# A change to a kernel

A Trainium2 kernel in raw Bass. Each change is traced through the code before it is run; then its result is given, and at the end why.

## The inputs

From the reference program:

~~~python
D_MODEL = 1024
BATCH = 1
SEQ = 512
DEPTH = 2
DEC_BATCH = 8
DEC_SEQ = 1
PAST_LEN = 1024
PAGE_SIZE = 128
DN_HEADS = 4
DN_DK = 128
DN_DV = 128
DN_CONV = 4
DN_CHUNK = 64
DA_HEADS = 4
DA_DH = 64
DA_DV = 2 * DA_DH
FFN_DIM = ((8 * D_MODEL // 3 + 127) // 128) * 128
PLE_DIM = 256
Q_BLOCK = 128
RMS_EPS = 1e-6
DN_QK = DN_HEADS * DN_DK
DN_V = DN_HEADS * DN_DV
DN_CONV_CH = 2 * DN_QK + DN_V
DA_QK = DA_HEADS * 2 * DA_DH
DA_V = DA_HEADS * DA_DV
IN_WIDTHS = (DN_CONV_CH, DN_V, DN_HEADS, DN_HEADS, DA_QK, DA_QK, DA_V, D_MODEL, D_MODEL)
D_IN = DN_CONV_CH + DN_V + 2 * DN_HEADS + 2 * DA_QK + DA_V + 2 * D_MODEL
kernel_name = "hybrid_deltanet_diffattn_macaron_step"
~~~

The reference program's inputs, by name, type and shape:

~~~text
x_prompt: float32 [1, 512, 1024]
x_sample: float32 [8, 1, 1024]
cache_k: float32 [2, 80, 128, 4, 128]
cache_v: float32 [2, 80, 128, 4, 128]
state_delta: float32 [2, 8, 4, 128, 128]
state_conv: float32 [2, 8, 3, 1536]
page_table: int32 [8, 8]
p_prompt: float32 [2, 1, 512, 256]
p_sample: float32 [2, 8, 1, 256]
norm_ffn1: float32 [2, 1024]
ffn1_w1: float32 [2, 1024, 2816]
ffn1_w3: float32 [2, 1024, 2816]
ffn1_w2: float32 [2, 2816, 1024]
norm_mix: float32 [2, 1024]
w_in: float32 [2, 1024, 5640]
dn_conv_w: float32 [2, 4, 1536]
dn_a_log: float32 [2, 4]
dn_dt_bias: float32 [2, 4]
dn_norm: float32 [2, 128]
da_lambda_q1: float32 [2, 64]
da_lambda_k1: float32 [2, 64]
da_lambda_q2: float32 [2, 64]
da_lambda_k2: float32 [2, 64]
da_norm: float32 [2, 128]
w_a: float32 [2, 512, 1024]
w_b: float32 [2, 512, 1024]
w_o: float32 [2, 1024, 1024]
norm_ffn2: float32 [2, 1024]
ffn2_w1: float32 [2, 1024, 2816]
ffn2_w3: float32 [2, 1024, 2816]
ffn2_w2: float32 [2, 2816, 1024]
norm_ple: float32 [2, 1024]
w_ple_gate: float32 [2, 1024, 1024]
w_ple: float32 [2, 256, 1024]
norm_final: float32 [1024]
~~~

## The kernel

This version passes the check below. Parts that the changes do not touch are left out, as marked.

~~~python
import math
from contextlib import ExitStack
import numpy as np
import concourse.bass as bass
from concourse import mybir
ALU = mybir.AluOpType
ACT = mybir.ActivationFunctionType
AXX = mybir.AxisListType.X
F32 = mybir.dt.float32
R32 = mybir.dt.float32r
I32 = mybir.dt.int32
P = 128
D = 1024
KD = D // P
SEQ = 512
NSEQ = 8
T = SEQ + NSEQ
HT = T // 2
DEPTH = 2
H = 4
# ... lines 21 to 24 left out
NPAGE = 8
PAST = PAGE * NPAGE
# ... lines 27 to 38 left out
C_ID, C_ONE, C_SLOPE, C_LI, C_OML, C_EPS, C_FOLD, NCC = 0, 128, 256, 260, 262, 264, 266, 274
# ... lines 40 to 43 left out
CH = 64
LV = 6
M_UPC, M_INC, M_GT, M_UP, M_BD, M_HALF, M_ML = 0, 64, 128, 256, 384, 512, 768
M_I64 = M_ML + CH * LV
M_DIST = M_I64 + CH
# ... lines 49 to 55 left out
NCM = M_SM + 4
# ... lines 57 to 69 left out
def mixer_constants():
    c = np.zeros((P, NCM), np.float32)
    i, j = np.arange(P)[:, None], np.arange(P)[None, :]
    same = i // CH == j // CH
    r, x = np.arange(P)[:, None] % CH, np.arange(CH)[None, :]
    c[:, M_UPC:M_UPC + CH] = r <= x
    c[:, M_INC:M_INC + CH] = r <= x
# ... lines 77 to 79 left out
    c[:CH, M_HALF:M_HALF + P] = 1.0
    c[CH:, M_HALF + P:M_HALF + 2 * P] = 1.0
    for l in range(LV):
        c[:, M_ML + CH * l:M_ML + CH * (l + 1)] = (x >> (l + 1) == r >> (l + 1)) & (x >> l & 1 == 1) & (r >> l & 1 == 0)
    c[:, M_I64:M_I64 + CH] = r == x
# ... lines 85 to 107 left out
    def at(self, step, layer, i=0):
        n = len(self.steps)
        return layer * (self.iters * n) + i * n + (self.bias + self.steps.index(step) + 1)
    def on(self, step, layer):
        self.count = self.count + 1
        assert self.at(step, layer) == self.bias + self.count, (step, layer, self.count)
        return self.sem
# ... lines 115 to 117 left out
def hybrid_trunk(nc, A, O):
    ctx = ExitStack()
    with ctx:
        base = [(nc.sbuf_base + 31) // 32 * 32]
        def at(name, shape, dt, offset):
            return nc.alloc_sbuf_tensor_at(name, shape, dt, offset=offset)
        def size(shape):
            return (int(np.prod(shape[1:])) * 4 + 31) // 32 * 32
        class Region:
            def __init__(self, start):
                self.at = start
            def sb(self, name, shape, dt=F32):
                t = at(name, shape, dt, self.at)
                self.at += size(shape)
# ... lines 132 to 145 left out
        CC = sb("CC", [P, NCC])
# ... lines 147 to 152 left out
        pages = sb("pages", [1, NSEQ * NPAGE], I32)
# ... lines 154 to 169 left out
        CM = mix.sb("CM", [P, NCM])
# ... lines 171 to 205 left out
        Ui, NT = d.sb("Ui", G2), d.sb("NT", G2)
        NTl = d.sb("NTl", [P, 2, 2, SEQ])
# ... lines 208 to 210 left out
        Pz = at("Pz", [P, NPAGE, 288], F32, scr_at + 4096)
        x0 = Region(raw_at)
        st1 = x0.sb("st1", [P, 4, SEQ])
        Tm, W = x0.sb("Tm", G2), x0.sb("W", G2)
# ... lines 215 to 243 left out
        pg = at("pg", [P, 2, 2, T], F32, g_at)
# ... lines 245 to 247 left out
        ps = ctx.enter_context(nc.psum_tensor("ps", [P, 8, 512], F32))
        ident = CC[:, C_ID:C_ID + P]
# ... lines 250 to 275 left out
        outs = sem("outs")
# ... lines 277 to 286 left out
        levels = range(1, LV)
# ... lines 288 to 307 left out
        l_dve = track("l_dve", "n0 n1", 4)
        def per(steps, *of):
            return " ".join(f"{n}{g}" for g in of for n in steps.split())
        lv = " ".join(f"w{l}0 w{l}1 t{l}0 u{l}0 t{l}1 u{l}1" for l in levels[:-1])
        d_pe = track("d_pe", "e0 qk0 x00 x01 kt0 vt0 kt1 vt1 e1 qk1 x10 x11 kt2 vt2 kt3 vt3 u00 t00 u01 t01 "
                     + lv + " w50 w51 u50 u51 kc0 kc1 vn0 ds0 " + " ".join(f"vn{n}" + (f" o{n // 2 - 1}" if n % 2 == 0 else "") + f" ds{n}" for n in range(1, 8)) + " o3")
        d_dve = track("d_dve", "z0 lb0 at0 nt0 qd00 z1 qd01 ke0 kd0 ke1 kd1 lb1 at1 nt1 qd10 qd11 ke2 kd2 ke3 kd3 t00 t01 "
                      + " ".join(f"t{l}0 t{l}1" for l in levels[:-1]) + " kc0 kc1 " + " ".join(f"vn{n} s{n} sd{n}" for n in range(7)) + " vn7 s7")
        d_act = track("d_act", "l0 x00 x01 vt0 vt1 l1 x10 x11 vt2 vt3 u00 u01 "
                      + " ".join(f"w{l}0 w{l}1 u{l}0 u{l}1" for l in levels) + " o0 o1 o2 o3")
        d_pool = track("d_pool", " ".join(f"m{l}0 m{l}1" for l in range(LV)))
        s_pe = track("s_pe", " ".join(f"r{b} t{b} o{b}0 o{b}1 o{b}2 o{b}3" for b in range(2)))
        s_dve = track("s_dve", "cols " + " ".join(f"u{b} x{b} m{b} o{b}0 o{b}1 o{b}2 o{b}3" for b in range(2)))
        s_pool = track("s_pool", "a0 a1")
        q_pe = track("q_pe", " ".join(f"k{j}" for j in range(3)) + " own k3 " + " ".join(f"k{j}" for j in range(4, 16)) + " p " + " ".join(f"v{j}" for j in range(16)) + " so")
        q_dve = track("q_dve", "qz own k0 max c pz o")
        q_act = track("q_act", "exp os")
        q_pool = track("q_pool", "qz pz")
        NI = 4 * H
        def item(i):
            return f"{i // 4}{i % 4}"
        def stage(i, turned, tok, now, out):
            return ((f" {out}{(i - 6) // 4}" if i >= 6 and i % 4 == 2 else "") + (f" {turned}{item(i - 2)}" if i > 1 else "")
                    + (f" {tok}{i // 4}" if i < NI and i % 4 == 1 and i > 1 else "") + (f" {now}{item(i)}" if i < NI else ""))
        a_pe = track("a_pe", "vt0" + "".join(stage(i, "at", "vt", "score", "out") for i in range(NI + 2)) + " out3")
        a_dve = track("a_dve", " ".join((f"attn{item(i - 1)} " if i else "") + (f"max{item(i)}" if i < NI else "") for i in range(NI + 1)))
        a_act = track("a_act", "vt0" + "".join(stage(i, "at", "vt", "exp", "out") for i in range(NI + 2)) + " out3")
        a_pool = track("a_pool", " ".join(f"b{h}" for h in range(H)))
        n_act = track("n_act", " ".join(f"rt{k - 1} sq{k} yh{k - 1}" if k else "sq0" for k in range(8)) + " rt7 yh7")
        n_pe = track("n_pe", " ".join(f"sum{k}" for k in range(8)))
        n_dve = track("n_dve", " ".join(f"y{k} yl{k}" for k in range(8)))
        g_act = track("g_act", " ".join(f"s{n}" for n in range(8)) + " h0 h1 h2 h3")
        g_dve = track("g_dve", "m0 l0 m1 l1 m2 l2 m3 l3")
        p_act = track("p_act", "hi")
        p_dve = track("p_dve", "lo")
        e_act = track("e_act", "s", 4)
        e_dve = track("e_dve", "x", 4)
        block = ctx.enter_context(nc.Block())
        def cache_pages(sp_, cache, L, t):
            s, half = (t % NSEQ, t // NSEQ) if t < 16 else ((t - 16) // 2, t % 2)
            for g in range(4):
                pg = sp_.value_load(pages[0:1, s * NPAGE + half * 4 + g:s * NPAGE + half * 4 + g + 1],
                                    min_val=0, max_val=A["cache_v"].shape[1] - 1)
                sp_.dma_start(kb[t % 4][:, g, :], cache[L, bass.ds(pg, 1)].rearrange("o p c -> p (o c)")
                              ).then_inc(k_load[t % 4], 16)
        def cache_ready(eng, L, t):
            eng.wait_ge(k_load[t % 4], (L * 8 + t // 4 + 1) * 64)
        @block.sync
        def _(sp_):
            def load(L, n, p, src, cols=2048):
                sp_.wait_ge(split_done, L * NB + (n + 1))
                half = cols // 2
                for a0 in (0, half):
                    sp_.dma_start(raw[:, p, a0:a0 + half], src[:, a0:a0 + half]).then_inc(raw_ready[p], 16)
            def dyn(w, L, i):
                return w[L, bass.ds(i, 1)].rearrange("o p c -> p (o c)")
            def ffn(L, nb, up, down, first=0):
                with sp_.Fori(first, KF // 2) as i:
                    for p in range(2):
                        load(L, nb + 2 * i + p, p, dyn(up, L, 2 * i + p))
                with sp_.Fori(0, KD) as i:
                    for hf in range(2):
                        load(L, nb + KF + 2 * i + hf, hf, dyn(down, L, 2 * i + hf), cols=11 * P)
            def seq(L, n0, n1):
                for n in range(n0, n1):
                    load(L, n, n % 2, A["w_in"][L, n - B_IN])
            def state_load(L, b):
                sp_.dma_start(st[b][:, :, :], A["state_delta"][L, 4 * b:4 * b + 4].rearrange("s h k v -> k s h v")
                              ).then_inc(st_load[b], 16)
            def state_store(L, b):
                sp_.wait_ge(s_dve.sem, s_dve.at(f"o{b}3", L))
                sp_.dma_start(O["delta_sample"][L, 4 * b:4 * b + 4].rearrange("s h k v -> k s h v"), st[b][:, :, :]
                              ).then_inc(st_out[b], 16)
            def x_in(n):
                sp_.dma_start(X[:, 2 * n:2 * n + 2, :], A["x"][:, 2 * n:2 * n + 2, :]).then_inc(x_load[n], 16)
            load(0, 0, 0, A["ffn1_up"][0, 0])
            sp_.dma_start(par[:, :], A["par"][:, 0:G_LAM]).then_inc(par_load, 16)
            x_in(0)
            for n in range(1, 4):
                x_in(n)
            sp_.dma_start(CC[:, :], A["const_core"]).then_inc(loads, 16)
            load(0, 1, 1, A["ffn1_up"][0, 1])
            sp_.dma_start(lrow[:, :], A["par"][:, G_LAM:NG]).then_inc(late_loads, 16)
            sp_.dma_start(pages[:, :], A["page_table"].rearrange("(o s) g -> o (s g)", o=1)).then_inc(late_loads, 16)
            for L in range(DEPTH):
                ffn(L, 0, A["ffn1_up"], A["ffn1_down"], first=1)
                seq(L, B_IN, B_IN + 2)
                sp_.wait_ge(evac, L * NE + (FREE + 30))
                sp_.dma_start(CM[:, :], A["const_mix"]).then_inc(cm_load, 16)
                sp_.dma_start(scin[:, :, :], A["state_conv"][L]).then_inc(sc_load, 16)
                sp_.dma_start(wba[:, :, :], A["w_ba"][L]).then_inc(ba_load, 16)
                seq(L, B_IN + 2, B_IN + 10)
                sp_.wait_ge(t_dve.sem, t_dve.at("csam", L))
                sp_.wait_ge(sc_load, L * 16 + 16)
                sp_.dma_start(O["conv_tail"][L], rawtail[:, :, :]).then_inc(tail_out, 16)
                sp_.dma_start(O["conv_old"][L], scin[:, :, 8:24]).then_inc(tail_out, 16)
                seq(L, B_IN + 10, B_IN + 14)
                sp_.wait_ge(evac, L * NE + 42 + FREE)
                sp_.dma_start(O["kv"][L], U[:, U_K:U_K + 2 * H, :]).then_inc(kv_out, 16)
                sp_.wait_ge(block_done, L * NB + (B_GATE - 1 + FREE))
                if L == 0:
                    sp_.wait_ge(late_loads, 32)
                for t in range(2):
                    cache_pages(sp_, A["cache_k"], L, t)
                sp_.wait_ge(split_done, L * NB + (B_GATE - 1 + FREE))
                state_load(L, 1)
                sp_.wait_ge(block_done, L * NB + (B_GATE + FREE))
                state_load(L, 0)
                for t in range(2, 4):
                    cache_pages(sp_, A["cache_k"], L, t)
                for t in range(4, 16):
                    sp_.wait_ge(q_pe.sem, q_pe.at(f"k{t - 4}", L))
                    cache_pages(sp_, A["cache_k"], L, t)
                    if t == 15:
                        state_store(L, 0)
                for t in range(16, 32):
                    sp_.wait_ge(q_pe.sem, q_pe.at(f"k{t - 4}" if t < 20 else f"v{t - 20}", L))
                    cache_pages(sp_, A["cache_v"], L, t)
                    if t == 19:
                        state_store(L, 1)
                    if t == 23:
                        for b in range(2):
                            sp_.wait_ge(st_out[b], L * 16 + 16)
                        load(L, B_GATE, 0, A["w_gate"][L, 0])
                sp_.wait_ge(d_dve.sem, d_dve.at("s7", L))
                for b in range(2):
                    sp_.dma_start(O["delta_prompt"][L, 0, b:H:2].rearrange("h k v -> k h v"), Sfin[:, 2 * b:2 * b + 2, :]
                                  ).then_inc(s_out, 16)
                sp_.wait_ge(a_pe.sem, a_pe.at("at33", L))
                load(L, B_GATE + 1, 1, A["w_gate"][L, 1])
                sp_.wait_ge(a_pe.sem, a_pe.at("out3", L))
                sp_.dma_start(PT[:, :, :], A["p"][L]).then_inc(p_load, 16)
                for n in range(2, 8):
                    load(L, B_GATE + n, n % 2, A["w_gate"][L, n])
                for n in range(4):
                    load(L, B_GATE + 8 + n, n % 2, A["w_ab"][L, n])
                for n in range(4):
                    load(L, B_O + n, n % 2, A["w_o"][L, n])
                ffn(L, B_UP2, A["ffn2_up"], A["ffn2_down"])
                for n in range(2):
                    load(L, B_PLE + n, n, A["w_ple"][L, n], cols=1024)
                for n in range(4):
                    load(L, B_PLE + 2 + n, n % 2, A["w_ple_gate"][L, n])
                if L + 1 < DEPTH:
                    for p in range(2):
                        load(L, NB + p, p, A["ffn1_up"][L + 1, p])
            for n, (m0, m1) in enumerate(((0, 2), (2, 4), (4, 6), (6, 7), (7, 8))):
                sp_.wait_ge(y_ready, m1)
                sp_.dma_start(O["y"][:, m0:m1, :], yT[:, m0:m1, :]).then_inc(outs, 16)
            sp_.wait_ge(outs, 16 * 5)
# ... lines 458 to 462 left out
        def eq(x):
            return x.unsqueeze(2).broadcast_to([x.shape[0], x.shape[1], P])
# ... lines 465 to 468 left out
        def part(b):
            return slice(CH * b, CH * (b + 1))
        def cell(x, h):
            return slice((2 * x + h // 2) * CH, (2 * x + h // 2 + 1) * CH)
        def turn(h):
            return 2 * (h % 2) + h // 2
        def wide(y, h):
            return slice((2 * y + h // 2) * P, (2 * y + h // 2 + 1) * P)
        def col4(x):
            return x.unsqueeze(2).broadcast_to([x.shape[0], x.shape[1], P])
        def grid(x):
            return x.rearrange("p (x a c) -> p a x c", x=4, a=2)
        def rows(o):
            return CM[:, o:o + CH].unsqueeze(1).broadcast_to([P, 2 * H, CH])
        def flat(x):
            return x.rearrange("p (a c) -> p a c", c=CH)
        def inner(x):
            return x.rearrange("p t h -> p (t h)").unsqueeze(2).broadcast_to([P, 2 * H, CH])
        TB, UB, WB = (4, 0), (5, 1), (7, 2)
        AB = [(2 * g + i, j) for g in range(2) for j in range(2) for i in range(2)]
        @block.tensor
        def _(pe):
            def product(slot, cols, ks, ms, rh, rl, bank, starts=True, stops=True, before=None, k0=0, at=0, done=block_done, each=None):
                for k in range(ks):
# ... lines 493 to 496 left out
                    for m in range(ms):
                        o = at + k * cols + m * P
                        h, l = whi[:, slot, o:o + P], wlo[:, slot, o:o + P]
                        for n, (w, x) in enumerate(((h, rh), (h, rl), (l, rh))):
                            for c in range(2):
                                last = nc.tensor.matmul(ps[:, bank + 2 * m + c, 0:HT], w,
# ... lines 503 to 516 left out
            def block8(L, n, u, p, nj, k=KD, rh=Hh, rl=Hl, before=None, k0=0):
                split_ready(L, n)
                banks_ready(L, u)
                if p == 1 and nj is not None:
# ... lines 521 to 577 left out
            def tr(out, in_, rows=P):
                return nc.tensor.transpose(out, in_, CC[0:rows, C_ID:C_ID + rows])
            def turned(b, where, in_, rows=P):
                out = ps[part(b), where[0], where[1]]
                return nc.tensor.matmul(out, in_, CC[0:rows, C_ID:C_ID + rows], start=True, stop=True)
            for L in range(DEPTH):
# ... lines 584 to 609 left out
                for n in range(8):
                    for b in range(2):
                        nc.tensor.matmul(ps[part(b), 6, n * 8:n * 8 + 8], BA[:, n * CH:(n + 1) * CH], CC[:, C_FOLD:C_FOLD + 2 * H],
# ... lines 613 to 623 left out
                nc.tensor.matmul(ps[:, 7, 0:16], CM[:, M_UP:M_UP + P], gv, start=True, stop=True)
                nc.tensor.matmul(ps[:, 7, 16:32], CM[:, M_BD:M_BD + P], gv, start=True, stop=True)
                for b in range(2):
                    last = nc.tensor.matmul(ps[:, 7, 32 + 16 * b:48 + 16 * b], CM[:, M_HALF + P * b:M_HALF + P * (b + 1)], gv,
# ... lines 628 to 636 left out
                def decay(G):
                    pe.wait_ge(d_dve.sem, d_dve.at(f"z{G}", L))
                    if G:
                        pe.wait_ge(d_act.sem, d_act.at("l0", L))
                    else:
                        pe.wait_ge(l_act.sem, l_act.at("rt1", L, 3))
                    nc.tensor.matmul(ps[:, 4, :], CM[:, M_GT:M_GT + P], Zx[:, :], start=True, stop=True).then_inc(d_pe.on(f"e{G}", L), 1)
                def grams(G):
                    if G:
                        pe.wait_ge(d_dve.sem, d_dve.at("nt0", L))
                    else:
                        pe.wait_ge(l_dve.sem, l_dve.at("n1", L, 3))
                        pe.wait_ge(t_dve.sem, t_dve.at("sab", L))
                    for x in range(4):
                        for h in range(H):
                            t = 256 * G + CH * x
                            last = nc.tensor.matmul(ps[part(h % 2), 5 + x // 2, wide(x % 2, h)].rearrange("p (a c) -> p a c", a=2),
                                                    U[:, 4 + h, t:t + CH], U[:, h:h + 5:4, t:t + CH], start=True, stop=True)
                    last.then_inc(d_pe.on(f"qk{G}", L), 1)
                def expand(G, b):
                    if G or b:
                        pe.wait_ge(d_act.sem, d_act.at("x00" if b and not G else f"x{G}0" if b else "x01", L))
                    else:
                        pe.wait_ge(t_dve.sem, t_dve.at("kdx", L))
                        pe.wait_ge(t_act.sem, t_act.at("decays", L))
                    nc.tensor.matmul(ps[:, 7, :], CM[:, M_HALF + P * b:M_HALF + P * (b + 1)], Zx[:, :], start=True, stop=True
                                     ).then_inc(d_pe.on(f"x{G}{b}", L), 1)
                def tokens(p):
                    k = 2 * (p % 2)
                    if p < 2:
                        banks_ready(L, 45)
                    else:
                        pe.wait_ge(d_dve.sem, d_dve.at(f"kd{p - 2}", L))
                        pe.wait_ge(d_act.sem, d_act.at(f"vt{p - 2}", L))
                    for v in range(2):
                        for y in range(2):
                            for h in range(H):
                                t = p * P + y * CH
                                last = turned(h % 2, (k + v, wide(y, h)), U[:, 4 + 4 * v + h, t:t + CH])
                        last.then_inc(d_pe.on(f"vt{p}" if v else f"kt{p}", L), 1)
                def cells(bank, lhs, rhs, start, stop):
                    for x in range(4):
                        for h in range(H):
                            last = nc.tensor.matmul(ps[part(h % 2), bank, cell(x, h)], lhs[part(h % 2), cell(x, h)],
                                                    rhs(part(h % 2), cell(x, h)), start=x == 0 and h < 2 if start is None else start,
                                                    stop=stop, skip_group_check=True)
                    return last
                def invert_first(G):
                    pe.wait_ge(d_pool.sem, d_pool.at(f"m0{G}", L))
                    if G:
                        pe.wait_ge(d_dve.sem, d_dve.at("kd3", L))
                        pe.wait_ge(d_act.sem, d_act.at("vt2", L))
                    else:
                        pe.wait_ge(d_act.sem, d_act.at("x11", L))
                        pe.wait_ge(d_dve.sem, d_dve.at("nt1", L))
                    n0 = NTl[:, G, 0, :]
                    nc.tensor.matmul(ps[:, UB[G], :], ident, n0, start=True, stop=False, skip_group_check=True
                                     ).then_inc(d_pe.on(f"u0{G}", L), 1)
                    cells(TB[G], n0, lambda r, c: CM[r, M_I64:M_I64 + CH], None, False).then_inc(d_pe.on(f"t0{G}", L), 1)
                def invert_low(l, G):
                    pe.wait_ge(d_pool.sem, d_pool.at(f"m{l}{G}", L))
                    pe.wait_ge(d_dve.sem, d_dve.at(f"t{l - 1}{G}", L))
                    if l > 1:
                        pe.wait_ge(d_act.sem, d_act.at(f"w{l - 1}{G}", L))
                    cells(WB[G], NTl[:, G, l % 2, :], lambda r, c: Tm[r, G, c], True, True).then_inc(d_pe.on(f"w{l}{G}", L), 1)
                def invert(l, G):
                    pe.wait_ge(d_act.sem, d_act.at(f"w{l}{G}", L))
                    pe.wait_ge(d_act.sem, d_act.at(f"u{l - 1}{G}", L))
                    if l < LV - 1:
                        cells(TB[G], Ui[:, G, :], lambda r, c: W[r, G, c], False, l == LV - 2).then_inc(d_pe.on(f"t{l}{G}", L), 1)
                    cells(UB[G], W[:, G, :], lambda r, c: Ui[r, G, c], False, l == LV - 1).then_inc(d_pe.on(f"u{l}{G}", L), 1)
                def kcd(G):
                    pe.wait_ge(d_act.sem, d_act.at(f"u5{G}", L))
                    for x in range(4):
                        for h in range(H):
                            b = h % 2
                            last = nc.tensor.matmul(ps[:, (TB, WB)[b][G], cell(x, h)], Ke[part(b), 2 * G + x // 2, wide(x % 2, h)],
                                                    Ui[part(b), G, cell(x, h)], start=True, stop=True)
                    last.then_inc(d_pe.on(f"kc{G}", L), 1)
                def state_read(b, s):
                    if s == 0:
                        pe.wait_ge(st_load[b], L * 16 + 16)
                        if b:
                            pe.wait_ge(s_dve.sem, s_dve.at("o03", L))
                        else:
                            pe.wait_ge(s_dve.sem, s_dve.at("cols", L))
                            pe.wait_ge(d_act.sem, d_act.at("vt3", L))
                    for h in range(H):
                        o = 2 * (s * H + h)
                        last = nc.tensor.matmul(ps[:, 3, o:o + 2], st[b][:, s, h * P:(h + 1) * P], dq[:, 4 * b + s, h, :],
                                                start=True, stop=True)
                    if s == 3:
                        if b == 0:
                            last = nc.tensor.matmul(ps[:, 3, 32:64], ones, qk[:, :, :].rearrange("p s h -> p (s h)"), start=True, stop=True)
                        last.then_inc(s_pe.on(f"r{b}", L), 1)
                def state_turn(b):
                    pe.wait_ge(s_dve.sem, s_dve.at(f"u{b}", L))
                    tr(ps[0:16, 3, 64:192], bk[:, 4 * b:4 * b + 4, :].rearrange("p s h -> p (s h)"))
                    tr(ps[0:16, 3, 192:320], ucol[:, :, :].rearrange("p s h -> p (s h)")).then_inc(s_pe.on(f"t{b}", L), 1)
                def state_outer(b, s):
                    pe.wait_ge(s_dve.sem, s_dve.at(f"o{b}{s - 1}" if s else f"m{b}", L))
                    nc.tensor.matmul(ps[:, 3, :], bkm[:, s, :], Uz[:, :, :].rearrange("p h c -> p (h c)"), start=True, stop=True
                                     ).then_inc(s_pe.on(f"o{b}{s}", L), 1)
                def own_score():
                    pe.wait_ge(q_dve.sem, q_dve.at("qz", L))
                    pe.wait_ge(d_act.sem, d_act.at("vt3", L))
# ... lines 743 to 745 left out
                def key(t):
                    s, half = t % NSEQ, t // NSEQ
                    cache_ready(pe, L, t)
                    if s == 0 and half:
# ... lines 750 to 758 left out
                def probs():
                    pe.wait_ge(q_dve.sem, q_dve.at("c", L))
                    pe.wait_ge(d_dve.sem, d_dve.at("kc0", L))
                    for g in range(NPAGE):
                        nc.tensor.matmul(ps[:, 7, 32 * g:32 * g + 32], Es[:, g * P:(g + 1) * P], Cm[:, :], start=True, stop=True)
                    nc.tensor.matmul(ps[:, 7, 256:288], ones, Co[:, :], start=True, stop=True).then_inc(q_pe.on("p", L), 1)
                def value(j):
                    s, half = j // 2, j % 2
# ... lines 767 to 770 left out
                    for g in range(4):
                        last = nc.tensor.matmul(ps[32 * g:32 * g + 32, 3, :], Pz[:, 4 * half + g, 32 * s:32 * s + 32], kb[j % 4][:, g, :],
                                                start=j == 0, stop=j == 15)
                    last.then_inc(q_pe.on(f"v{j}", L), 1)
                def sample_out():
                    pe.wait_ge(q_act.sem, q_act.at("os", L))
                    for h in range(H):
                        last = nc.tensor.matmul(ps[:, 3, h * NSEQ:(h + 1) * NSEQ], Osb[:, h * P:(h + 1) * P],
                                                CM[:, M_SEL + h * NSEQ:M_SEL + (h + 1) * NSEQ], start=True, stop=True)
# ... lines 780 to 788 left out
                def att_scores(h, q):
# ... lines 790 to 794 left out
                    for m in range(2):
                        r = slice(HD * m, HD * (m + 1))
# ... lines 797 to 815 left out
                def scan_new(n):
# ... lines 817 to 819 left out
                    else:
                        pe.wait_ge(d_dve.sem, d_dve.at("kc1", L))
                        pe.wait_ge(d_act.sem, d_act.at("u51", L))
                    for a in range(2):
                        for h in (2 * a, 2 * a + 1):
                            b = part(h % 2)
                            last = nc.tensor.matmul(ps[b, 0, wide(0, h)], Ui[b, G, cell(x, h)], Vt[b, n // 2, wide(n % 2, h)],
                                                    start=True, stop=n == 0)
                        if n:
                            for h in (2 * a, 2 * a + 1):
                                last = nc.tensor.matmul(ps[part(h % 2), 0, wide(0, h)], U[:, 4 + h, CH * n:CH * (n + 1)],
                                                        S[:, n % 2, turn(h), :], start=False, stop=True)
                    last.then_inc(d_pe.on(f"vn{n}", L), 1)
                def scan_state(n):
                    pe.wait_ge(d_dve.sem, d_dve.at(f"vn{n}", L))
                    if n % 2 == 0 and n:
                        pe.wait_ge(d_act.sem, d_act.at(f"o{n // 2 - 1}", L))
                    for h in range(H):
                        b = part(h % 2)
                        last = nc.tensor.matmul(ps[:, 1 + h % 2, wide(0, h)], Kd[b, n // 2, wide(n % 2, h)], vn[b, n % 2, wide(0, h)],
                                                start=True, stop=True)
                    last.then_inc(d_pe.on(f"ds{n}", L), 1)
                def scan_out(n):
                    G, x, y = n // 4, n % 4, n % 2
                    def out(h):
                        return ps[:, 1 + h % 2, 256 + h // 2 * P + CH * y:256 + h // 2 * P + CH * (y + 1)]
                    for a in range(2):
                        if n:
                            for h in (2 * a, 2 * a + 1):
                                nc.tensor.matmul(out(h), S[:, n % 2, turn(h), :], U[:, h, CH * n:CH * (n + 1)], start=True, stop=False)
                        for h in (2 * a, 2 * a + 1):
                            b = part(h % 2)
                            last = nc.tensor.matmul(out(h), vn[b, n % 2, wide(0, h)], attnT[b, G, cell(x, h)], start=n == 0, stop=True)
                    if y:
                        last.then_inc(d_pe.on(f"o{n // 2}", L), 1)
# ... lines 855 to 943 left out
                pe.wait_ge(d_act.sem, d_act.at("o3", L))
# ... lines 945 to 1011 left out
        def split_chunk_act(act, L, nj, m, par, ready):
# ... lines 1013 to 1015 left out
            nc.scalar.activation(col(Hh, m), Xc(m), ACT.Copy, scale=gain(L, nj, m)).then_inc(hh_ready, 1)
# ... lines 1017 to 1032 left out
        def _(act):
            def A_(out, in_, func, **kw):
                return nc.scalar.activation(out, in_, func, **kw)
            def hi(L, n, p, i_half, cols=2048):
                act.wait_ge(block_done, L * NB + n + 1)
                act.wait_ge(raw_ready[p], L * (NB // 2 * 32) + i_half * 32 + 32)
                A_(whi[:, p, 0:cols], raw[:, p, 0:cols], ACT.Copy).then_inc(hi_done, 1)
# ... lines 1040 to 1044 left out
            def ffn(L, nb, ub, nj, hid):
                with act.Fori(0, KF // 2) as i:
                    for p in range(2):
# ... lines 1048 to 1052 left out
                        A_(col(Gh, m), tb[:, p, :], ACT.Copy).then_inc(gh_done, 1)
# ... lines 1054 to 1059 left out
                if hid:
                    act.wait_ge(p_load, L * 16 + 16)
                    A_(PTh[:, :, :], PT[:, :, :], ACT.Copy).then_inc(p_act.sem, 1)
# ... lines 1063 to 1073 left out
            A_(whi[:, 0, 0:1024], raw[:, 0, 0:1024], ACT.Copy).then_inc(first_hi, 1)
            act.wait_ge(x_load[0], 16)
            act.wait_ge(par_load, 16)
            A_(Hh[:, 0, :], X[:, 0, :], ACT.Copy, scale=gain(0, 0, 0)).then_inc(hh_ready, 1)
            A_(whi[:, 0, 1024:2048], raw[:, 0, 1024:2048], ACT.Copy).then_inc(hi_done, 1)
# ... lines 1079 to 1089 left out
            for L in range(DEPTH):
# ... lines 1091 to 1101 left out
                for k in range(KD):
                    last = A_(wbg[:, k, :], wba[:, k, :], ACT.Copy, scale=gain(L, 1, k))
# ... lines 1104 to 1136 left out
                l2_root(2, 1)
                l2_squares(3)
                act.wait_ge(t_dve.sem, t_dve.at("kdx", L))
                A_(egn[:, :, :], gcs[:, :, :], ACT.Exp)
                A_(ekd[:, :, :], kdx[:, :, :], ACT.Exp)
                A_(dl[:, :, :, :].rearrange("p b n a -> p (b n a)"), ps[:, 7, 32:64], ACT.Exp).then_inc(t_act.on("decays", L), 1)
                A_(sp[0:NSEQ, 4, :], gg[0:NSEQ, 4, :], ACT.Exp).then_inc(t_act.on("asam", L), 1)
                l2_root(3, 0)
                hi(L, 51, 1, 25)
                l2_root(3, 1)
                def decay(G):
                    act.wait_ge(d_pe.sem, d_pe.at(f"e{G}", L))
                    if G:
                        act.wait_ge(d_dve.sem, d_dve.at("nt0", L))
                    else:
                        act.wait_ge(l_dve.sem, l_dve.at("n1", L, 3))
                    A_(Lx[:, :], ps[:, 4, :], ACT.Exp).then_inc(d_act.on(f"l{G}", L), 1)
                def expand(G, b):
                    act.wait_ge(d_pe.sem, d_pe.at(f"x{G}{b}", L))
                    if G or b:
                        act.wait_ge(d_dve.sem, d_dve.at("qd00" if b and not G else f"qd{G}0" if b else "qd01", L))
                    A_(Eb[:, :], ps[:, 7, :], ACT.Exp).then_inc(d_act.on(f"x{G}{b}", L), 1)
                def values(p):
                    act.wait_ge(d_pe.sem, d_pe.at(f"vt{p}", L))
                    A_(Vt[:, p, :], ps[:, 1 + 2 * (p % 2), :], ACT.Copy).then_inc(d_act.on(f"vt{p}", L), 1)
                def first(G):
                    act.wait_ge(d_pe.sem, d_pe.at(f"u0{G}", L))
                    A_(Ui[:, G, :], ps[:, UB[G], :], ACT.Copy).then_inc(d_act.on(f"u0{G}", L), 1)
                def level_w(l, G):
                    act.wait_ge(d_pe.sem, d_pe.at(f"w{l}{G}", L))
                    A_(W[:, G, :], ps[:, WB[G], :], ACT.Copy).then_inc(d_act.on(f"w{l}{G}", L), 1)
                def level_u(l, G):
                    act.wait_ge(d_pe.sem, d_pe.at(f"u{l}{G}", L))
                    A_(Ui[:, G, :], ps[:, UB[G], :], ACT.Copy).then_inc(d_act.on(f"u{l}{G}", L), 1)
                def att_tok(h):
                    act.wait_ge(a_pe.sem, a_pe.at(f"vt{h}", L))
                    if h > 1:
                        act.wait_ge(a_pe.sem, a_pe.at(f"out{h - 2}", L))
                    A_(vtok[:, h % 2, :], ps[:, 6, :], ACT.Copy).then_inc(a_act.on(f"vt{h}", L), 1)
                def att_exp(h, q):
                    n = (q + 1) * P
                    act.wait_ge(a_dve.sem, a_dve.at(f"max{h}{q}", L))
                    for m in range(2):
                        last = A_(sc[:, q % 2, m, 0:n], sc[:, q % 2, m, 0:n], ACT.Exp, scale=SCALE, bias=nm[:, q % 2, m:m + 1],
                                  accum_out=sm[:, q % 2, m:m + 1])
                    last.then_inc(a_act.on(f"exp{h}{q}", L), 1)
                def att_tr(h, q):
                    act.wait_ge(a_pe.sem, a_pe.at(f"at{h}{q}", L))
                    A_(aT[:, 0:q + 1, q * P:(q + 1) * P], ps[:, 6, 0:(q + 1) * P].rearrange("p (t c) -> p t c", c=P), ACT.Copy
                       ).then_inc(a_act.on(f"at{h}{q}", L), 1)
                def att_out(h):
                    act.wait_ge(a_pe.sem, a_pe.at(f"out{h}", L))
                    A_(U[:, U_Q + h, 0:SEQ], ps[:, 7, :], ACT.Copy).then_inc(a_act.on(f"out{h}", L), 1)
                def scan_out(p):
                    act.wait_ge(d_pe.sem, d_pe.at(f"o{p}", L))
                    A_(U[:, 8:12, p * P:(p + 1) * P].rearrange("p (a r) c -> p r a c", r=2),
                       ps[:, 1:3, 256:512].rearrange("p r (a c) -> p r a c", a=2), ACT.Copy).then_inc(d_act.on(f"o{p}", L), 1)
                def normal(m):
                    A_(Hh[:, m, :], X[:, m, :], ACT.Copy, scale=gain(L, 1, m)).then_inc(hg_done, 1)
                decay(0)
                expand(0, 0)
                expand(0, 1)
                values(0)
                values(1)
                decay(1)
                expand(1, 0)
                expand(1, 1)
                values(2)
                values(3)
                first(0)
                first(1)
# ... lines 1208 to 1217 left out
                act.wait_ge(d_pe.sem, d_pe.at("kc1", L))
# ... lines 1219 to 1240 left out
                A_(Osb[:, :], ps[:, 3, :], ACT.Copy).then_inc(q_act.on("os", L), 1)
# ... lines 1242 to 1258 left out
                def head_high(k):
                    act.wait_ge(n_dve.sem, n_dve.at(f"y{k}", L))
                    A_(Yh[:, k, :], U[:, 8 + k if k < 4 else U_Q + k - 4, :], ACT.Copy).then_inc(n_act.on(f"yh{k}", L), 1)
# ... lines 1262 to 1271 left out
                for i in range(4):
                    hi(L, B_GATE + 10 + i, i % 2, 31 + i // 2)
                    act.wait_ge(g_dve.sem, g_dve.at(f"m{i}", L))
                    A_(Mh[:, 2 * i:2 * i + 2, :], sg[:, 0, 2 * i:2 * i + 2, :], ACT.Copy).then_inc(g_act.on(f"h{i}", L), 1)
# ... lines 1276 to 1281 left out
                for i in range(3):
# ... lines 1283 to 1285 left out
                    A_(pg[:, i % 2, :, :], pg[:, i % 2, :, :], ACT.Sigmoid).then_inc(e_act.sem, 1)
# ... lines 1287 to 1289 left out
                def next_high(m):
                    if m < KD - 2:
                        act.wait_ge(h_free, L * (KD - 1) + m + 1)
                    A_(Hh[:, m, :], X[:, m, :], ACT.Copy, scale=gain(L, 4, m)).then_inc(hh_ready, 1)
# ... lines 1294 to 1296 left out
                A_(pg[:, 1, 0, :], pg[:, 1, 0, :], ACT.Sigmoid).then_inc(sg_ready, 1)
# ... lines 1298 to 1302 left out
                if L + 1 < DEPTH:
                    next_high(3)
                    act.wait_ge(evac, L * NE + 101 + (FREE + 1))
                    A_(pg[:, 1, 1, :], pg[:, 1, 1, :], ACT.Sigmoid).then_inc(e_act.sem, 1)
# ... lines 1307 to 1314 left out
            def gate_half(c):
                act.wait_ge(half_evac2, c + 1)
                A_(pg[:, 1, 1, c * HT:(c + 1) * HT], pg[:, 1, 1, c * HT:(c + 1) * HT], ACT.Sigmoid).then_inc(half_gate, 1)
# ... lines 1318 to 1331 left out
        def _(pool):
# ... lines 1333 to 1338 left out
            def blocks(L, n0, pairs, cols=2048):
                with pool.Fori(0, pairs) as i:
                    for p in range(2):
                        lo(L, n0 + 2 * i + p, p, cols)
# ... lines 1343 to 1348 left out
            for L in range(DEPTH):
# ... lines 1350 to 1354 left out
                def mask(l, G):
                    if l:
                        if l > 1:
                            pool.wait_ge(d_pe.sem, d_pe.at(f"w{l - 2}{G}" if l > 2 else f"t0{G}", L))
                    else:
                        pool.wait_ge(d_dve.sem, d_dve.at(f"nt{G}", L))
                    last = nc.gpsimd.tensor_tensor(flat(NTl[:, G, l % 2, :]), flat(NT[:, G, :]), rows(M_ML + CH * l), ALU.mult)
                    if l == 0:
                        pool.drain()
                        last = nc.gpsimd.tensor_tensor(flat(NTl[:, G, 0, :]), flat(NTl[:, G, 0, :]), rows(M_I64), ALU.add)
# ... lines 1365 to 1375 left out
                for l in range(2, LV):
                    if l == LV - 1:
# ... lines 1378 to 1380 left out
                pool.wait_ge(d_pe.sem, d_pe.at("w51", L))
                nc.gpsimd.memset(Pz[:, :, :], 0.0).then_inc(q_pool.on("pz", L), 1)
                for h in range(H):
# ... lines 1384 to 1387 left out
                    nc.gpsimd.tensor_scalar(bias[h % 2][:, :], CM[:, M_DIST:M_DIST + SEQ], CC[:, C_SLOPE + h:C_SLOPE + h + 1], None, ALU.mult
# ... lines 1389 to 1391 left out
        def _(dve):
# ... lines 1393 to 1469 left out
            for L in range(DEPTH):
# ... lines 1471 to 1533 left out
                for b in range(2):
                    V.tensor_copy(bt[part(b), :, 0:4, :].rearrange("p k t (y a) -> p k (t y) a", a=2),
                                  ps[part(b), 6, b:64:2].rearrange("p (n k a) -> p k n a", k=2, a=2))
# ... lines 1537 to 1571 left out
                def spread(G):
                    if G:
                        dve.wait_ge(d_pe.sem, d_pe.at("x01", L))
                    z, g = gates(G)
                    TT(z, inner(g), rows(M_UPC), ALU.mult).then_inc(d_dve.on(f"z{G}", L), 1)
                def decays(G):
                    dve.wait_ge(d_act.sem, d_act.at(f"l{G}", L))
                    TT(flat(Lx[:, :]), flat(Lx[:, :]), rows(M_INC), ALU.mult)
                    dve.drain()
                    TT(flat(Lb[:, :]), flat(Lx[:, :]), inner(negb[:, 2 * G:2 * G + 2, :]), ALU.mult).then_inc(d_dve.on(f"lb{G}", L), 1)
                    dve.wait_ge(d_pe.sem, d_pe.at(f"qk{G}", L))
                    gram = ps[:, 5:7, :].rearrange("p y (z a c) -> p (y z) a c", a=2, c=CH)
# ... lines 1584 to 1586 left out
                def queries(G, b):
                    dve.wait_ge(d_act.sem, d_act.at(f"x{G}{b}", L))
                    q = U[:, b:4:2, 256 * G:256 * (G + 1)].rearrange("p a (x c) -> p a x c", x=4)
                    TT(q, q, grid(Eb[:, :]), ALU.mult).then_inc(d_dve.on(f"qd{G}{b}", L), 1)
                def keys(p):
                    dve.wait_ge(d_pe.sem, d_pe.at(f"kt{p}", L))
# ... lines 1593 to 1595 left out
                def level(l, G):
                    dve.wait_ge(d_pe.sem, d_pe.at(f"t{l}{G}", L))
                    V.tensor_copy(Tm[:, G, :], ps[:, TB[G], :]).then_inc(d_dve.on(f"t{l}{G}", L), 1)
                def kcd(G):
                    dve.wait_ge(d_pe.sem, d_pe.at(f"kc{G}", L))
                    for b in range(2):
                        last = V.tensor_copy(U[:, 4 + b:8:2, 256 * G:256 * (G + 1)].rearrange("p a (x c) -> p a x c", x=4),
                                             grid(ps[:, (TB, WB)[b][G], :]))
# ... lines 1604 to 1619 left out
                def state_rows(b):
                    dve.wait_ge(s_pe.sem, s_pe.at(f"t{b}", L))
                    TT(bkm[:, :, :], ps[0:16, 3, 64:192].unsqueeze(1).broadcast_to([16, 4, P]), col4(CM[0:16, M_SM:M_SM + 4]), ALU.mult)
                    TT(Uz[:, :, :], ps[0:16, 3, 192:320].unsqueeze(1).broadcast_to([16, H, P]), col4(CM[0:16, M_HM:M_HM + H]), ALU.mult
# ... lines 1624 to 1629 left out
                def query_mask():
                    dve.wait_ge(q_pool.sem, q_pool.at("qz", L))
                    v = qz[:, :].rearrange("p (s c) -> p s c", c=129)
                    for m in range(2):
                        r = slice(HD * m, HD * (m + 1))
# ... lines 1635 to 1637 left out
                def own_sum():
                    dve.wait_ge(s_pe.sem, s_pe.at("r0", L))
                    TT(ownx[:, :], CM[:, M_OWN:M_OWN + NSEQ], ps[:, 3, 320:320 + NSEQ], ALU.mult)
                    dve.drain()
                    V.reduce_sum(own[:, :], ownx[:, :], AXX).then_inc(q_dve.on("own", L), 1)
                def scores(half):
                    dve.wait_ge(q_pe.sem, q_pe.at(f"k{8 * half + 7}", L))
                    last = TT(Es[:, half * SEQ:(half + 1) * SEQ], CM[:, M_BIAS + half * SEQ:M_BIAS + (half + 1) * SEQ], ps[:, 6, :], ALU.add)
                    if half == 0:
# ... lines 1647 to 1654 left out
                def coefs():
                    dve.wait_ge(q_act.sem, q_act.at("exp", L))
                    TT(ls[:, :], ls[:, :], eo[:, :], ALU.add)
                    V.scalar_tensor_tensor(out=cf[:, :], in0=CM[:, M_MAP + 1:M_MAP + 2], scalar=nlam[:, 0:1],
                                           in1=CM[:, M_MAP:M_MAP + 1], op0=ALU.mult, op1=ALU.add)
# ... lines 1660 to 1664 left out
                    V.tensor_scalar(Cm[:, :], CM[:, M_CMAT:M_CMAT + NSEQ * H], cf[:, 0:1], None, ALU.mult)
                    dve.drain()
                    V.tensor_scalar(Co[:, :], Cm[:, :], eo[:, 0:1], None, ALU.mult).then_inc(q_dve.on("c", L), 1)
                def prob_mask():
# ... lines 1669 to 1671 left out
                    V.tensor_copy(v[:, :, :, 0:H], ps[:, 7, 0:256].rearrange("p (g s h) -> p g s h", g=NPAGE, s=NSEQ))
# ... lines 1673 to 1697 left out
                def scan_new(n):
                    dve.wait_ge(d_pe.sem, d_pe.at(f"vn{n}", L))
# ... lines 1700 to 1702 left out
                def scan_state(n):
                    dve.wait_ge(d_pe.sem, d_pe.at(f"ds{n}", L))
# ... lines 1705 to 1742 left out
                for l in levels:
# ... lines 1744 to 1749 left out
                    if l < LV - 1:
# ... lines 1751 to 1759 left out
                    if l < LV - 1:
# ... lines 1761 to 1771 left out
                dve.wait_ge(d_pe.sem, d_pe.at("u51", L))
# ... lines 1773 to 1787 left out
                for m in range(KD):
                    dve.wait_ge(hg_done, L * KD + m + 1)
                    if m == 3:
                        dve.wait_ge(d_pe.sem, d_pe.at("o3", L))
# ... lines 1792 to 1882 left out
                for i in range(3):
                    done(L, B_PLE + 2 + i)
                    for q in range(2):
                        last = TT(halves(pg[:, i % 2, q, :]), pair(4 * (i % 2) + 2 * q), halves(R[:, :]), ALU.mult)
# ... lines 1887 to 1890 left out
                    TT(pg[:, i % 2, :, :], pg[:, i % 2, :, :], pu[:, 2 * i:2 * i + 2, :], ALU.mult)
                    dve.drain()
                    TT(X[:, 2 * i:2 * i + 2, :], X[:, 2 * i:2 * i + 2, :], pg[:, i % 2, :, :], ALU.add).then_inc(e_dve.sem, 1)
# ... lines 1894 to 1897 left out
                TT(halves(pg[:, 1, 0, :]), pair(4), halves(R[:, :]), ALU.mult).then_inc(pg_ready, 1)
# ... lines 1899 to 1901 left out
                TT(pg[:, 1, 0, :], pg[:, 1, 0, :], pu[:, 6, :], ALU.mult)
                dve.drain()
                TT(X[:, 6, :], X[:, 6, :], pg[:, 1, 0, :], ALU.add).then_inc(x_ready6, 1)
                if L + 1 == DEPTH:
                    square_sum(6)
                else:
                    low(1)
                    done(L, B_PLE + 5)
                    TT(halves(pg[:, 1, 1, :]), pair(6), halves(R[:, :]), ALU.mult).then_inc(evac, 1)
# ... lines 1911 to 1914 left out
                    TT(pg[:, 1, 1, :], pg[:, 1, 1, :], pu[:, 7, :], ALU.mult)
                    dve.drain()
                    TT(X[:, 7, :], X[:, 7, :], pg[:, 1, 1, :], ALU.add).then_inc(e_dve.sem, 1)
# ... lines 1918 to 1924 left out
            for c in range(2):
                t = slice(c * HT, (c + 1) * HT)
                dve.wait_ge(half_product, c + 1)
                TT(pg[:, 1, 1, t], ps[:, 6 + c, 0:HT], R[:, t], ALU.mult).then_inc(half_evac2, 1)
                dve.wait_ge(half_gate, c + 1)
                TT(pg[:, 1, 1, t], pg[:, 1, 1, t], pu[:, 7, t], ALU.mult)
                dve.drain()
                TT(X[:, KD - 1, t], X[:, KD - 1, t], pg[:, 1, 1, t], ALU.add).then_inc(half_x, 1)
# ... lines 1933 to 1949 left out
def col_blocks(w, k, cols):
    n = w.shape[2] // cols
# ... lines 1952 to 1954 left out
def layout(a):
# ... lines 1956 to 1962 left out
    both = np.stack([a["dn_a_log"], a["dn_dt_bias"]])
    halves = np.repeat(both.reshape(2, DEPTH, 1, H // 2, 2).repeat(8, 2).reshape(2 * DEPTH, 16, 2).transpose(2, 0, 1), CH, 0)
# ... lines 1965 to 1981 left out
    o["cache_k"] = a["cache_k"].transpose(0, 1, 4, 3, 2).reshape(DEPTH, -1, P, SEQ)
    o["cache_v"] = a["cache_v"].reshape(DEPTH, -1, P, SEQ)
# ... lines 1984 to 1988 left out
def kernel(**inputs):
# ... lines 1990 to 1992 left out
    arrays, ins, outs = {}, {}, {}
    given = {n: np.asarray(a) for n, a in inputs.items()}
    for name, a in [*layout(given).items(), *((n, f()) for n, f in _CONST.items())]:
        a = np.ascontiguousarray(a)
        arrays[f"in_{name}"] = a
        ins[name] = nc.dram_tensor(f"in_{name}", a.shape, mybir.dt.from_np(a.dtype), kind="ExternalInput").ap()
    for name, shape in _OUTS:
        outs[name] = nc.dram_tensor(f"out_{name}", shape, F32, kind="ExternalOutput").ap()
    hybrid_trunk(nc, ins, outs)
# ... lines 2002 to 2012 left out
~~~

## The check

Each version is built for the chip and then run in the instruction-level simulator with its race detector on. The run must end, and the outputs must be finite and agree with the reference within bounds. A version can fail by a data race, a semaphore race, a deadlock, NaN or inf, wrong values, a read of memory that it has not written, or a refusal by the build. The simulator fills memory that was never written with NaN and refuses most reads of bytes that still belong to an earlier tile.

## Change 1, to the kernel above

~~~diff
--- before.py
+++ after.py
@@ -674,12 +674,15 @@
                                 t = p * P + y * CH
                                 last = turned(h % 2, (k + v, wide(y, h)), U[:, 4 + 4 * v + h, t:t + CH])
                         last.then_inc(d_pe.on(f"vt{p}" if v else f"kt{p}", L), 1)
-                def cells(bank, lhs, rhs, start, stop):
-                    for x in range(4):
-                        for h in range(H):
-                            last = nc.tensor.matmul(ps[part(h % 2), bank, cell(x, h)], lhs[part(h % 2), cell(x, h)],
-                                                    rhs(part(h % 2), cell(x, h)), start=x == 0 and h < 2 if start is None else start,
-                                                    stop=stop, skip_group_check=True)
+                def cells(bank, lhs, rhs, start, stop, rows=0, outs=0):
+                    for x2 in range(0, 4, 2):
+                        for h2 in range(0, H, 2):
+                            for h in (h2, h2 + 1):
+                                for x in (x2, x2 + 1):
+                                    r, o = part((h + rows * x) % 2), part((h + outs * x) % 2)
+                                    first = x2 == 0 and h2 == 0 and x == (0 if outs == 0 else h)
+                                    last = nc.tensor.matmul(ps[o, bank, cell(x, h)], lhs[r, cell(x, h)], rhs(r, cell(x, h)),
+                                                            start=first if start is None else start, stop=stop, skip_group_check=True)
                     return last
                 def invert_first(G):
                     pe.wait_ge(d_pool.sem, d_pool.at(f"m0{G}", L))
@@ -690,21 +693,25 @@
                         pe.wait_ge(d_act.sem, d_act.at("x11", L))
                         pe.wait_ge(d_dve.sem, d_dve.at("nt1", L))
                     n0 = NTl[:, G, 0, :]
-                    nc.tensor.matmul(ps[:, UB[G], :], ident, n0, start=True, stop=False, skip_group_check=True
-                                     ).then_inc(d_pe.on(f"u0{G}", L), 1)
+                    for x in range(4):
+                        for b in range(2):
+                            c = slice(P * x, P * (x + 1))
+                            last = nc.tensor.matmul(ps[part((b + x) % 2), UB[G], c], CM[part(b), M_I64:M_I64 + CH], n0[part(b), c],
+                                                    start=x == 0, stop=False, skip_group_check=True)
+                    last.then_inc(d_pe.on(f"u0{G}", L), 1)
                     cells(TB[G], n0, lambda r, c: CM[r, M_I64:M_I64 + CH], None, False).then_inc(d_pe.on(f"t0{G}", L), 1)
                 def invert_low(l, G):
                     pe.wait_ge(d_pool.sem, d_pool.at(f"m{l}{G}", L))
                     pe.wait_ge(d_dve.sem, d_dve.at(f"t{l - 1}{G}", L))
                     if l > 1:
                         pe.wait_ge(d_act.sem, d_act.at(f"w{l - 1}{G}", L))
-                    cells(WB[G], NTl[:, G, l % 2, :], lambda r, c: Tm[r, G, c], True, True).then_inc(d_pe.on(f"w{l}{G}", L), 1)
+                    cells(WB[G], NTl[:, G, l % 2, :], lambda r, c: Tm[r, G, c], True, True, outs=1).then_inc(d_pe.on(f"w{l}{G}", L), 1)
                 def invert(l, G):
                     pe.wait_ge(d_act.sem, d_act.at(f"w{l}{G}", L))
                     pe.wait_ge(d_act.sem, d_act.at(f"u{l - 1}{G}", L))
                     if l < LV - 1:
-                        cells(TB[G], Ui[:, G, :], lambda r, c: W[r, G, c], False, l == LV - 2).then_inc(d_pe.on(f"t{l}{G}", L), 1)
-                    cells(UB[G], W[:, G, :], lambda r, c: Ui[r, G, c], False, l == LV - 1).then_inc(d_pe.on(f"u{l}{G}", L), 1)
+                        cells(TB[G], Ui[:, G, :], lambda r, c: W[r, G, c], False, l == LV - 2, rows=1).then_inc(d_pe.on(f"t{l}{G}", L), 1)
+                    cells(UB[G], W[:, G, :], lambda r, c: Ui[r, G, c], False, l == LV - 1, rows=1, outs=1).then_inc(d_pe.on(f"u{l}{G}", L), 1)
                 def kcd(G):
                     pe.wait_ge(d_act.sem, d_act.at(f"u5{G}", L))
                     for x in range(4):
@@ -1167,7 +1174,14 @@
                     A_(W[:, G, :], ps[:, WB[G], :], ACT.Copy).then_inc(d_act.on(f"w{l}{G}", L), 1)
                 def level_u(l, G):
                     act.wait_ge(d_pe.sem, d_pe.at(f"u{l}{G}", L))
-                    A_(Ui[:, G, :], ps[:, UB[G], :], ACT.Copy).then_inc(d_act.on(f"u{l}{G}", L), 1)
+                    if l < LV - 1:
+                        A_(Ui[:, G, :], ps[:, UB[G], :], ACT.Copy).then_inc(d_act.on(f"u{l}{G}", L), 1)
+                        return
+                    to = Ui[:, G, :].rearrange("p (x y c) -> p x y c", y=2, c=P)
+                    of = ps[:, UB[G], :].rearrange("p (x y c) -> p x y c", y=2, c=P)
+                    A_(to[:, :, 0], of[:, :, 0], ACT.Copy)
+                    A_(to[part(0), :, 1], of[part(1), :, 1], ACT.Copy)
+                    A_(to[part(1), :, 1], of[part(0), :, 1], ACT.Copy).then_inc(d_act.on(f"u{l}{G}", L), 1)
                 def att_tok(h):
                     act.wait_ge(a_pe.sem, a_pe.at(f"vt{h}", L))
                     if h > 1:
~~~

### Trace

1. The diff, hunk by hunk.
 - `cells` gains `rows` and `outs`. The loop becomes x2, h2, h, x. Row half is `r = part((h + rows * x) % 2)`, output half is `o = part((h + outs * x) % 2)`, and the `start` rule changes.
 - `invert_first`: the single `ident` matmul into bank UB[G] (5 or 1) becomes eight 64-row matmuls with `CM[.., M_I64]`. `t0` into TB[G] (4 or 0) keeps the default arguments.
 - `invert_low`: WB[G] (7 or 2) gets `outs=1`.
 - `invert`: T gets `rows=1`; U gets `rows=1, outs=1`.
 - ACT `level_u`: at l = 5 three copies replace one, and two of them move data between partition halves. No semaphore is added.

2. Data layout of U. Previously chunk x, head h sat in half h%2 at columns `cell(x, h)`. The new `u0` writes `ps[part((b + x) % 2), UB[G], c]` from `n0[part(b), c]` with c = 128x..128x+127.
 For x = 0, b = 0 goes to half 0 and b = 1 to half 1. For x = 1, b = 0 goes to half 1 and b = 1 to half 0. x = 3 matches x = 1.
 The columns 128x.. cover `cell(x, h)` for both heads of one parity. M_I64 is `r == x` in every 64-row half, so each product is a copy. Ui therefore holds odd chunks with halves exchanged, and `first(G)` copies it as is.

3. Does every reader inside the inversion know the exchange?
 - `invert_low` reads NTl and Tm at `part(h % 2)` and writes W at `part((h + x) % 2)`, so W is exchanged.
 - `invert` T reads Ui and W at `(h + x) % 2` and writes Tm's bank at h%2, so it is plain.
 - `invert` U reads W and Ui exchanged and writes exchanged.
 - `t0` reads n0 plain and writes plain. The layouts agree.

4. Do start flags lose a partial sum? On this chip a starting matmul clears the whole bank over the quadrants it writes.
 - `u0`: x = 0 starts once in half 0 (b = 0) and once in half 1 (b = 1), both before any other write of that half. x = 1..3 overwrite on clear bits. All 512 columns of both halves are set before u1 accumulates.
 - `t0`: the order is h = 0 with x = 0, 1, then h = 1 with x = 0, 1. The start at (0, 0) covers half 0. The start at h = 1, x = 0 covers half 1, which h = 0 never wrote. h = 2, 3 come without start. Nothing is cleared late.
 - W uses start and stop on every product and never accumulates, so cleared bits do not matter; the data stays.

5. The final un-exchange. `to` and `of` split columns into x (2), y (2), c (128), so y = 1 is chunk 1 or 3. Even chunks are copied straight, odd chunks are copied half 1 to half 0 and back. Ui is then plain for `kcd` (`Ui[part(b), G, cell(x, h)]`) and `scan_new`.
 The source is PSUM and the destination is SBUF, so no copy reads bytes an earlier one wrote. Only the third increments `u5{G}`. ScalarE is a strict FIFO, and `att_exp` uses the same last-increments form. Each source and destination starts at partition 0 or 64. The overwritten Ui was last read by PE's u5, which the wait on `u5{G}` in `d_pe` covers. This place closes.

6. Counts and names. `u0`, `t0`, `w`, `u` each still increment once, on the last matmul, and matmuls complete in program order, so the tracks stay in step. `rows` inside `cells` is an integer, and the mask helper of that name is not called there. `part` exists at the outer level.

7. Tile positions. Operands on rows 64..127 with output partitions 0..63 give tile (64, 0), with starts that are multiples of 32. Legal in form.
 Which row tiles now write which PSUM half? Before, r and o were both `part(h % 2)`, so half 0 of a bank was written only by row tile 0 and half 1 only by row tile 64.

8. Running `invert_low` with `outs=1`, first four products, as (row tile, output half):
 h=0,x=0: (0, 0). h=0,x=1: (0, 64). h=1,x=0: (64, 64). h=1,x=1: (64, 0).
 The second and third both write bank WB[G], partitions 64..127, from row tiles 0 and 64, back to back, with nothing between them. The fourth writes half 0, which the first wrote from row tile 0. The columns differ, but the bank and quadrants are the same. The h2 = 2 and x2 = 2 trips repeat the pattern.

9. `invert` T with `rows=1`: h=0,x=0 is (0, 0) and h=0,x=1 is (64, 0), adjacent, both in bank TB[G] partitions 0..63. h=1,x=0 is (64, 64) and h=1,x=1 is (0, 64), the same again.
 U with both flags has r = o, so each half keeps one row tile. `u0`: x=0,b=1 is (64, 64) and the next, x=1,b=0, is (0, 64), both in UB[G] partitions 64..127. This is the first meeting of the pattern, at G = 0, bank 5, layer 0.

10. Is it enough that PE issues in order? The Trainium skill's PSUM page says different column tiles may share a bank at once, but different row tiles may not, and software must synchronise them. It measures two TensorE writes from different row tiles into one bank × quadrant raising the collision error. The TensorE page says matmuls on distinct tiles run concurrently, starting about 4 ns apart. In-order completion does not keep two streams from overlapping: tile (64, 64) streams 128 columns while tile (0, 64) starts.
 Is there a semaphore between them? `u0` increments only on `last`, and no PE wait stands inside either loop. Nothing separates the writes.

11. Does unchanged code already contain this overlap? `kcd` picks bank `(TB, WB)[b][G]` by row half b, and `scan_state` and `scan_out` pick bank `1 + h % 2` by the same parity. `scan_new` keeps row half and output half equal for its 64-row products; its other products use all 128 rows, so they occupy both row groups. The printed code gives each row tile its own bank or half; the change drops that separation.

12. Weighing. Arithmetic, flags, counts and the final copy close. The open fault is the unsynchronised pair of row tiles in one bank × quadrant, first at `u0` for G = 0, then `w` and `t` at every level. It follows from program order alone and appears on every schedule. The remaining doubt is whether the race detector follows row tiles within one engine; a PSUM bank conflict is listed among the data races. The forecast is that the run stops on such a conflict in the new `invert_first`.

Verdict before the run: it fails with a data race (chance of passing: 24 in 100).

### Result

The version failed with a data race.

~~~text
PsumBankConflict: PSUM bank conflict (core 0): PE WRITE(ps) and the earlier PE WRITE(ps) both use PSUM bank 5, partitions 64-95, and nothing orders them: the earlier instruction is PE instruction #4682 and engine PE is only synchronized with PE instructions through #4672. PSUM collision: two Tensor Engine matmuls from different row tiles (stationary operands at SBUF partitions 64 and 0, tiling mode 64x64) write the same PSUM bank quadrant (partitions 64-127 and 64-127) without ordering. The PE array runs different row tiles of one tiling mode concurrently; on trn2 this is NRT error 1004 (PSUM_COLLISION) at 4 or more fp32 columns per matmul and silently wrong sums at 1-2 columns.
Prior Instruction I-6824 :  PE Matmult out=[dt.float32@ps_set+264704:[[4096, 64], [1, 128]]] in=[dt.float32@NTl_115_set+131072:[[2048, 64], [1, 128]], dt.float32@CM_70_set+182528:[[2834, 64], [1, 64]]] start_tensor_calc=True stop_tensor_calc=False tile_size=(64, 64) tile_position=(64, 64) 
Current Instruction I-6825 :  PE Matmult out=[dt.float32@ps_set+264832:[[4096, 64], [1, 128]]] in=[dt.float32@NTl_115_set+128:[[2048, 64], [1, 128]], dt.float32@CM_70_set+1152:[[2834, 64], [1, 64]]] start_tensor_calc=False stop_tensor_calc=False tile_size=(64, 64) tile_position=(0, 64) 
~~~

## Trying a fix

Step 9 found this, and step 10 that nothing separates the writes. I-6824, tile (64, 64), is `u0` at x=0, b=1; I-6825, tile (0, 64), is x=1, b=0; both write bank 5, partitions 64-127. Steps 8 and 9 name the same fault in `w` and `t`.

~~~diff
--- before.py
+++ after.py
@@ -309,7 +309,7 @@
         def per(steps, *of):
             return " ".join(f"{n}{g}" for g in of for n in steps.split())
-        lv = " ".join(f"w{l}0 w{l}1 t{l}0 u{l}0 t{l}1 u{l}1" for l in levels[:-1])
+        lv = " ".join(f"wh{l}0 w{l}0 wh{l}1 w{l}1 th{l}0 t{l}0 u{l}0 th{l}1 t{l}1 u{l}1" for l in levels[:-1])
         d_pe = track("d_pe", "e0 qk0 x00 x01 kt0 vt0 kt1 vt1 e1 qk1 x10 x11 kt2 vt2 kt3 vt3 u00 t00 u01 t01 "
-                     + lv + " w50 w51 u50 u51 kc0 kc1 vn0 ds0 " + " ".join(f"vn{n}" + (f" o{n // 2 - 1}" if n % 2 == 0 else "") + f" ds{n}" for n in range(1, 8)) + " o3")
+                     + lv + " wh50 w50 wh51 w51 u50 u51 kc0 kc1 vn0 ds0 " + " ".join(f"vn{n}" + (f" o{n // 2 - 1}" if n % 2 == 0 else "") + f" ds{n}" for n in range(1, 8)) + " o3")
         d_dve = track("d_dve", "z0 lb0 at0 nt0 qd00 z1 qd01 ke0 kd0 ke1 kd1 lb1 at1 nt1 qd10 qd11 ke2 kd2 ke3 kd3 t00 t01 "
                       + " ".join(f"t{l}0 t{l}1" for l in levels[:-1]) + " kc0 kc1 " + " ".join(f"vn{n} s{n} sd{n}" for n in range(7)) + " vn7 s7")
@@ -675,13 +675,14 @@
                                 last = turned(h % 2, (k + v, wide(y, h)), U[:, 4 + 4 * v + h, t:t + CH])
                         last.then_inc(d_pe.on(f"vt{p}" if v else f"kt{p}", L), 1)
-                def cells(bank, lhs, rhs, start, stop, rows=0, outs=0):
-                    for x2 in range(0, 4, 2):
-                        for h2 in range(0, H, 2):
-                            for h in (h2, h2 + 1):
-                                for x in (x2, x2 + 1):
-                                    r, o = part((h + rows * x) % 2), part((h + outs * x) % 2)
-                                    first = x2 == 0 and h2 == 0 and x == (0 if outs == 0 else h)
-                                    last = nc.tensor.matmul(ps[o, bank, cell(x, h)], lhs[r, cell(x, h)], rhs(r, cell(x, h)),
-                                                            start=first if start is None else start, stop=stop, skip_group_check=True)
+                def cells(bank, lhs, rhs, start, stop, rows=0, outs=0, mid=None):
+                    for y in range(2):
+                        for x in (y, y + 2):
+                            for h in range(H):
+                                r, o = part((h + rows * x) % 2), part((h + outs * x) % 2)
+                                last = nc.tensor.matmul(ps[o, bank, cell(x, h)], lhs[r, cell(x, h)], rhs(r, cell(x, h)),
+                                                        start=x == 0 and h < 2 if start is None else start, stop=stop, skip_group_check=True)
+                        if mid and y == 0:
+                            last.then_inc(d_pe.on(mid, L), 1)
+                            pe.wait_ge(d_pe.sem, d_pe.at(mid, L))
                     return last
                 def invert_first(G):
@@ -697,5 +698,5 @@
                         for b in range(2):
                             c = slice(P * x, P * (x + 1))
-                            last = nc.tensor.matmul(ps[part((b + x) % 2), UB[G], c], CM[part(b), M_I64:M_I64 + CH], n0[part(b), c],
+                            last = nc.tensor.matmul(ps[part((b + x) % 2), UB[G], c], ident[:, part(b)], n0[:, c],
                                                     start=x == 0, stop=False, skip_group_check=True)
                     last.then_inc(d_pe.on(f"u0{G}", L), 1)
@@ -706,10 +707,12 @@
                     if l > 1:
                         pe.wait_ge(d_act.sem, d_act.at(f"w{l - 1}{G}", L))
-                    cells(WB[G], NTl[:, G, l % 2, :], lambda r, c: Tm[r, G, c], True, True, outs=1).then_inc(d_pe.on(f"w{l}{G}", L), 1)
+                    cells(WB[G], NTl[:, G, l % 2, :], lambda r, c: Tm[r, G, c], True, True, outs=1, mid=f"wh{l}{G}"
+                          ).then_inc(d_pe.on(f"w{l}{G}", L), 1)
                 def invert(l, G):
                     pe.wait_ge(d_act.sem, d_act.at(f"w{l}{G}", L))
                     pe.wait_ge(d_act.sem, d_act.at(f"u{l - 1}{G}", L))
                     if l < LV - 1:
-                        cells(TB[G], Ui[:, G, :], lambda r, c: W[r, G, c], False, l == LV - 2, rows=1).then_inc(d_pe.on(f"t{l}{G}", L), 1)
+                        cells(TB[G], Ui[:, G, :], lambda r, c: W[r, G, c], False, l == LV - 2, rows=1, mid=f"th{l}{G}"
+                              ).then_inc(d_pe.on(f"t{l}{G}", L), 1)
                     cells(UB[G], W[:, G, :], lambda r, c: Ui[r, G, c], False, l == LV - 1, rows=1, outs=1).then_inc(d_pe.on(f"u{l}{G}", L), 1)
                 def kcd(G):
~~~

`u0` now selects each 64-row half through all 128 rows of `ident`, so one row group spans every write to its bank. `w` and `t` finish even chunks, wait on their own count, then write odd chunks from the other row tile. `u` keeps equal halves. The new steps in `d_pe` must match the issue order of the left-out level loop; that order, and whether the detector accepts a wait of PE on itself, are the remaining risks. Chance of passing: 84 in 100.

The patched version passed the check.

The run confirms that `u0` through `ident`, and `w` and `t` split by a wait of PE on its own count, satisfy the check; it was not run on a chip. No run tested the split alone. The forecast's "every write to its bank" is too wide: `u` later writes that bank with 64-row products. The patch cures the fault. It gives up the 64-row products of `u0` and any overlap between even and odd chunks in `w` and `t`.

## Why change 1 failed

The deciding rule is in the message and in the Trainium skill's PSUM page: different row tiles of one tiling mode may not write one bank quadrant without synchronisation. Disjoint columns do not help. Before the change, `cells` took both the row half and the output half from `part(h % 2)`, so each half of a bank kept one row tile, and `u0` was one full-array product.

A chip would be harmed: the message gives a runtime error at this width, and the skill page measured the same for such pairs.

The trace in hindsight. The forecast was right, with the right pair, and the deciding steps 9 and 10 hold.

The result settles step 12's doubt: the checker does follow row tiles within the tensor engine. Step 12 says that a PSUM bank conflict is listed among the data races; the printed check names only "a data race", and it is the result that counts this conflict as one. Its "at every level" holds for `w` alone: `invert` issues `t` only for `l < LV - 1`, and `t0` keeps row half and output half equal. The conflicts named for `w` and `t` in steps 8 and 9 were never reported, since the failing run stopped at `u0`; the patched version orders them before they can show. The exchanged layout of steps 2 and 3 and the final copy of step 5 are kept in the patched version and passed with it. The start rule of `t0` in step 4 was replaced there, so the change's own version of it stays unrun.

To carry over. When a change lets the input half and output half of 64-row matmuls vary separately, list (row tile, bank, output quadrant) for all products that no wait separates, not only for neighbours. Two row tiles of one tiling mode on one bank quadrant need a synchronisation between them, even at disjoint columns.
